# A change to a kernel

A Trainium2 kernel in raw Bass. Each change is traced through the code before it is run; then its result is given, and at the end why.

## The inputs

From the reference program:

~~~python
D_MODEL = 1024
BATCH = 1
SEQ = 2048
DEPTH = 1
EPS = 1e-6
GLA_HEADS = 4
GLA_DK = 48
GLA_DV = 96
GLA_QK_WIDTH = GLA_HEADS * GLA_DK
GLA_WIDTH = GLA_HEADS * GLA_DV
GLA_RANK = 16
GLA_GATE_NORM = 16.0
GLA_CHUNK = 64
FOX_HEADS = 6
FOX_DH = 64
FOX_WIDTH = FOX_HEADS * FOX_DH
FOX_BLOCK = 128
MEM_LEN = 256
MEM_HEADS = 4
MEM_DH = 64
MEM_WIDTH = MEM_HEADS * MEM_DH
MIX_WIDTH = GLA_WIDTH + FOX_WIDTH + MEM_WIDTH
IN_SPLITS = (GLA_QK_WIDTH, GLA_QK_WIDTH, GLA_WIDTH, GLA_RANK, GLA_WIDTH,
             FOX_WIDTH, FOX_WIDTH, FOX_WIDTH, FOX_HEADS, FOX_WIDTH,
             MEM_WIDTH, MEM_WIDTH)
IN_COLS = sum(IN_SPLITS)
kernel_name = "hymba_gla_fox_memory_block"
_drawn_inputs = setup_inputs
def setup_inputs(seed: int = 0) -> dict:
    key = jax.random.key(seed)
    ks = jax.random.split(key, 14)
    f32 = jnp.float32
    nrm = lambda k, s: jax.random.normal(k, s, f32)
    return {
        "x": nrm(ks[0], (BATCH, SEQ, D_MODEL)),
        "mem": nrm(ks[1], (BATCH, MEM_LEN, D_MODEL)),
        "norm_g": 1.0 + 0.02 * nrm(ks[2], (DEPTH, D_MODEL)),
        "w_in": nrm(ks[3], (DEPTH, D_MODEL, IN_COLS)) * D_MODEL ** -0.5,
        "w_alpha_up": nrm(ks[4], (DEPTH, GLA_RANK, GLA_QK_WIDTH)) * GLA_RANK ** -0.5,
        "b_alpha": 0.1 * nrm(ks[5], (DEPTH, GLA_QK_WIDTH)),
        "b_forget": 2.0 + 0.5 * nrm(ks[6], (DEPTH, FOX_HEADS)),
        "gla_norm_g": 1.0 + 0.02 * nrm(ks[7], (DEPTH, GLA_DV)),
        "mem_norm_g": 1.0 + 0.02 * nrm(ks[8], (DEPTH, D_MODEL)),
        "w_mem_kv": nrm(ks[9], (DEPTH, D_MODEL, 2 * MEM_WIDTH)) * D_MODEL ** -0.5,
        "w_out": nrm(ks[10], (DEPTH, MIX_WIDTH, D_MODEL)) * MIX_WIDTH ** -0.5,
        "final_norm_g": 1.0 + 0.02 * nrm(ks[11], (D_MODEL,)),
    }
def setup_inputs(seed=0):
    import zlib
    import numpy as np
    out = dict(_drawn_inputs(seed))
    spreads = {}
    factors = {'norm_g': 3.728,
     'b_alpha': 3.483,
     'gla_norm_g': 8.0,
     'mem_norm_g': 8.0,
     'final_norm_g': 2.829}
    for name, (base, spread) in spreads.items():
        noise = np.random.default_rng([zlib.crc32(name.encode()), seed]).standard_normal(out[name].shape)
        drawn = base * np.exp(spread * noise) if base else spread * noise
        out[name] = __import__('jax').numpy.asarray(drawn.astype(out[name].dtype))
    for name, factor in factors.items():
        out[name] = (out[name] * factor).astype(out[name].dtype)
    return out
~~~

## The kernel

This version passes the check below. Parts that the changes do not touch are left out, as marked.

~~~python
import concourse.bass as bass
from concourse import mybir
from contextlib import ExitStack
F32 = mybir.dt.float32
F32R = mybir.dt.float32r
BF16 = mybir.dt.bfloat16
ALU = mybir.AluOpType
ACT = mybir.ActivationFunctionType
AX = mybir.AxisListType
P = 128
D = 1024
T = 2048
M = 256
KT = D // P
TT = T // P
EPS = 1e-6
CH = 512
NCH = T // CH
GLA_H, GLA_DK, GLA_DV, GLA_R, GLA_C, GLA_GATE = 4, 48, 96, 16, 64, 16.0
FOX_H, DH = 6, 64
MEM_H = 4
MIX_T = 8
TOK_C = FOX_H * DH + FOX_H + GLA_R
FGLR = FOX_H + GLA_R
NSPLIT, NGATE, NRAW = 8, 8, 6
NCOL = NSPLIT + NGATE + NRAW
# ... lines 27 to 29 left out
HI, LO = 0, 1
PASSES = [(HI, HI), (HI, LO), (LO, HI)]
class Scratch:
    def __init__(self, nc):
        def dram(name, shape, dt):
            return nc.dram_tensor(name, shape, dt).ap()
        self.split = dram("scr_split", [NSPLIT, 2, P, T], F32)
        self.gates = dram("scr_gates", [NGATE, P, T], F32)
        self.raw = dram("scr_raw", [NRAW * P, T], F32)
        self.fox_v = dram("scr_fox_v", [FOX_H, P, TT, 2 * DH], F32)
        self.mem_k = dram("scr_mem_k", [2, 2, P, M], F32)
        self.mem_v = dram("scr_mem_v", [MEM_H, P, 2, 2 * DH], F32)
        self.lr = dram("scr_lr", [GLA_R, T], F32)
        self.gla_b = dram("scr_gla_b", [64 + GLA_DK, 2, T], F32)
        self.crow = dram("scr_crow", [4, FOX_H, T], F32)
        self.mix = dram("scr_mix", [TT, P, MIX_T, P], F32)
class Pools:
    def __init__(self, nc, ctx, tag, clears=False):
        self.nc, self.ctx, self.tag = nc, ctx, tag
        self.cleared = [] if clears else None
        if clears:
            ctx.callback(self.clear)
    def clear(self):
        self.nc.clear_and_free_semaphores(self.cleared)
        self.nc.all_engine_barrier()
    def sb(self, name, shape, dt=F32, side="left"):
        return self.ctx.enter_context(self.nc.sbuf_tensor(f"{self.tag}_{name}", shape, dt, side=side))
    def ps(self, name, shape, dt=F32):
        return self.ctx.enter_context(self.nc.psum_tensor(f"{self.tag}_{name}", shape, dt))
    def sem(self, name):
        if self.cleared is None:
            return self.ctx.enter_context(self.nc.semaphore(f"{self.tag}_{name}"))
        sem = self.nc.alloc_semaphore(f"{self.tag}_{name}")
        self.cleared.append(sem)
        return sem
class Constants:
    MADE = 9
    def __init__(self, nc, ctx):
        k = Pools(nc, ctx, "all")
        self.ident = k.sb("ident", [P, P])
        self.ident_b = k.sb("ident_b", [P, P], BF16)
        self.fox_mask = k.sb("fox_mask", [P, P], BF16)
        self.gla_mask = k.sb("gla_mask", [P, 4, P])
        self.made = k.sem("made")
    def make(self, pool):
        made, fox_mask, gla_mask = self.made, self.fox_mask, self.gla_mask
# ... lines 76 to 90 left out
def memory_keys_values(nc, scr, consts, tokens, mem, mem_norm_g, w_mem_kv):
    ident = consts.ident
    MT = M // P
# ... lines 94 to 96 left out
    ctx = ExitStack()
    with ctx:
# ... lines 99 to 105 left out
        ss, ms, rstd, half = (k.sb(n, [P, MT]) for n in ("ss", "ms", "rstd", "half"))
        tps = [k.ps(f"tps{i}", [P, 4, P]) for i in range(2)]
        kps, vps = k.ps("kps", [P, MT, M]), k.ps("vps", [P, MT, M])
        x_loaded0, x_loaded1, g_loaded, w_loaded0, w_loaded1, filled, squared, mean_done, rstd_done, normed = map(
            k.sem, "x_loaded0 x_loaded1 g_loaded w_loaded0 w_loaded1 filled squared mean_done rstd_done normed".split())
        transposed, hi_done, lo_done, w_hi, w_lo, k_done, v_done, ev_hi, ev_lo, stored = map(
            k.sem, "transposed hi_done lo_done w_hi w_lo k_done v_done ev_hi ev_lo stored".split())
# ... lines 113 to 117 left out
        with nc.Block() as block:
# ... lines 119 to 213 left out
            def _(pe):
# ... lines 215 to 233 left out
                for t in range(MT):
                    for kk in range(KT):
                        for n, (a, b) in enumerate(PASSES):
                            mm = nc.tensor.matmul(vps[:, t, :], xT[a][:, kk, t * P:(t + 1) * P],
                                                  wp[b][:, kk, M:2 * M],
                                                  start=(kk == 0 and n == 0), stop=(kk == KT - 1 and n == 2))
# ... lines 240 to 251 stand in the diff
        self.w = [r.sb(f"w{i}", [P, KT, TOK_C], F32R, side="right") for i in (HI, LO)]
        self.slot = [[k.sb(f"slot{s}{i}", [P, KT, P], F32R) for i in (HI, LO)] for s in range(2)]
        self.cols_loaded = [k.sem(f"cols_loaded{s}") for s in range(2)]
        k = Pools(nc, ctx_steps, "tok", clears=True)
        self.tps = [k.ps(f"tps{c}", [P, 4, P]) for c in range(2)]
        self.junk = k.ps("junk", [P, 2 * CH])
        (self.g_loaded, self.w_hi, self.w_lo, self.squared, self.mean_done, self.rstd_done, self.normed,
         self.transposed, self.hi_done, self.lo_done) = map(
            k.sem, "g_loaded w_hi w_lo squared mean_done rstd_done normed transposed hi_done lo_done".split())
        self.x_loaded = [k.sem(f"x_loaded{s}") for s in range(2)]
        self.w_loaded = [k.sem(f"w_loaded{s}") for s in range(self.RAW)]
    def first_loads(self, sp):
        for t in range(2):
            sp.dma_start(self.xin[t][:, :], self.x_t[t]).then_inc(self.x_loaded[t], 16)
            if t == 0:
                sp.dma_start(self.g[:, :], self.norm_g[0].partition_broadcast(P)).then_inc(self.g_loaded, 16)
        for kk in range(KT):
            if kk >= self.RAW:
                sp.wait_ge(self.w_lo, kk - self.RAW + 1)
            sp.dma_start(self.w_raw[kk % self.RAW][:, :], self.w_tok[:, kk, :]
                         ).then_inc(self.w_loaded[kk % self.RAW], 16)
# ... lines 273 to 298 left out
    def transposes(self, pe, h, s, first=False):
# ... lines 300 to 324 left out
    ctx = ExitStack()
# ... lines 326 to 436 left out
class ColumnUnits:
    KINDS = ["raw"] * NRAW + ["gate"] * NGATE + ["split"] * NSPLIT
    FIRST_SPLIT = NRAW + NGATE
    UNITS = NCOL * NCH
# ... lines 441 to 443 left out
    TURNS = MEM_H * NCH
# ... lines 445 to 451 left out
    def sent_before(cls, u):
        return 16 * sum(cls.sends(i) for i in range(u % 2, u, 2))
    @classmethod
    def turn_at(cls, u, lag):
        t = u - cls.M0 - lag
        return t if 0 <= t < cls.TURNS else None
    @classmethod
# ... lines 459 to 465 stand in the diff
    NS = CU.STEPS
    HB = 64
    KR = HB + GLA_DK
    W2 = 2 * GLA_DV
    GV = GLA_H * GLA_DV
    RING = 4
    PAIRS = 2
    QKW = GLA_H * GLA_DK
# ... lines 474 to 476 left out
    QT, MB = CH // P, M // P
    MSCALE = DH ** -0.5
    turns = [(2 * r + e, g) for r in range(MEM_H // 2) for g in range(NCH) for e in range(2)]
    ctx = ExitStack()
    with ctx:
# ... lines 482 to 484 left out
        stage = [[k.sb(f"stage{s}{i}", [P, CH]) for i in (HI, LO)] for s in range(2)]
# ... lines 486 to 505 left out
        with gla_ctx:
# ... lines 507 to 516 left out
            on, mx = kg.sb("on", [P, GV]), [kg.sb(f"mx{s}", [P, 3, P]) for s in range(2)]
            kps, aps, ops, ots = (kg.ps(n, [P, CH]) for n in ("kps", "aps", "ops", "ots"))
# ... lines 519 to 522 left out
        prob = [k.sb(f"prob{s}", [P, QT, M]) for s in range(2)]
        mgate, low, o = k.sb("mgate", [P, CH]), k.sb("low", [P, CH]), k.sb("o", [P, CH])
        pT = [[k.sb(f"pT{j}{i}", [P, CH], F32R) for i in (HI, LO)] for j in range(MB)]
        om = k.sb("om", [P, CH])
# ... lines 527 to 535 stand in the diff
            k.sem, ("pads w_loaded gn_loaded lr_loaded kept z_done z_abs z_min z_exp z_ln la_done b_done "
                    "b_stored cleared").split())
        (in_loaded0, in_loaded1, v_loaded0, v_loaded1, gate_loaded0, gate_loaded1, tail_done, ep_done, em_done, ee_done, vT_done, v_copied,
         qd_done, qpad_done, k_decayed, prep_done, kT_done, attn_done, kv_done, o_done, oT_done, k_copied, masked,
         state_done, squared, ms_done, rstd_done, on_done, gate_ready, mixed, mix_stored0,
         mix_stored1) = map(
            k.sem, ("in_loaded0 in_loaded1 v_loaded0 v_loaded1 gate_loaded0 gate_loaded1 tail_done ep_done em_done ee_done vT_done v_copied "
                    "qd_done qpad_done k_decayed prep_done kT_done attn_done kv_done o_done oT_done k_copied masked "
# ... lines 544 to 559 stand in the diff
        CLEARS = 4 + 1 + RING * PAIRS
        raw = scr.raw.rearrange("(j p) t -> j p t", p=P)
        with nc.Block() as block:
            @block.sync
            def _(sp):
                def load_inputs(n):
                    s, cols = n % 2, slice(n * P, (n + 1) * P)
# ... lines 567 to 580 left out
                def load_values(n):
                    if n >= 2:
                        sp.wait_ge(vT_done, n - 1)
                    src = scr.raw[2 * QKW:2 * QKW + GV, n * P:(n + 1) * P].rearrange("(j p) t -> p j t", p=P)
                    sp.dma_start(vc[n % 2][:, :, :], src).then_inc(v_loaded[n % 2], 16)
# ... lines 586 to 623 left out
                def load_queries(t):
                    h, g = turns[t]
                    if t >= 2:
                        sp.wait_ge(m_scored, 2 * (t - 1))
                    for i in (HI, LO):
                        sp.dma_start(mq[t % 2][half(i), :].bitcast(F32),
                                     scr.split[h // 2, i, half(h % 2), g * CH:(g + 1) * CH]).then_inc(mq_loaded[t % 2], 16)
                def load_memory_gate(n):
                    h, g = turns[2 * n]
                    if n:
                        sp.wait_ge(m_gated, n)
                    else:
                        sp.wait_ge(mixed, NS)
                    sp.dma_start(mgate[:, :], scr.gates[6 + h // 2, :, g * CH:(g + 1) * CH]).then_inc(m_gate_loaded, 16)
                def store_memory_mix(n):
                    h, g = turns[2 * n]
# ... lines 640 to 645 stand in the diff
                        c = (2 * p + e) * GLA_DK
                        sp.dma_start(wup[p][:, HB * e:HB * e + GLA_DK], w_alpha_up[0, :, c:c + GLA_DK]
                                     ).then_inc(w_loaded, 16)
                        sp.dma_start(bup[p][HB * e:HB * e + GLA_DK, :],
                                     b_alpha[0:1, c:c + GLA_DK].rearrange("a n -> n a")).then_inc(w_loaded, 16)
# ... lines 651 to 657 left out
                for u in range(CU.UNITS):
# ... lines 659 to 693 left out
                    if t is not None and t + 2 < CU.TURNS:
                        load_queries(t + 2)
                    t = CU.turn_at(u, 2)
                    if t is not None and t % 2 == 1:
# ... lines 698 to 709 stand in the diff
# ... lines 710 to 1130 left out
            def _(pool):
                def split(j):
                    s = j % 2
                    pool.wait_ge(cols_loaded[s], 16 * (j // 2 + 1))
                    if j >= 2:
                        pool.wait_ge(projected, NCH * (j - 1))
                    nc.gpsimd.tensor_scalar(w[s][HI][:, :, :], w_raw[s][:, :, :], 1.0, 1.0, ALU.mult, ALU.mult
                                            ).then_inc(w_hi, 1)
                    pool.wait_ge(w_hi, j + 1)
                    nc.gpsimd.tensor_tensor(w[s][LO][:, :, :], w_raw[s][:, :, :], w[s][HI][:, :, :].bitcast(F32),
                                            ALU.subtract).then_inc(w_lo, 1)
# ... lines 1142 to 1188 left out
                def decayed_keys(n):
# ... lines 1190 to 1199 left out
                    pool.wait_ge(k_decayed, 2 * n + 2)
# ... lines 1201 to 1206 stand in the diff
                    pool.wait_ge(rstd_done, NS)
                    for h in range(MEM_H):
                        pool.memset(mkb[h][half(1), :].bitcast(F32), 0.0).then_inc(m_filled, 1)
                    pool.wait_ge(m_filled, MEM_H)
                def memory_norm(t):
                    pool.wait_ge(m_inverted, t + 1)
                    for i in range(QT):
                        nc.gpsimd.tensor_scalar(prob[t % 2][:, i, :], prob[t % 2][:, i, :], rinv[t % 2][:, i:i + 1], 1.0,
                                                ALU.mult, ALU.mult).then_inc(m_normed, 1)
# ... lines 1216 to 1230 left out
                for u in range(CU.UNITS):
# ... lines 1232 to 1237 left out
                    if n is not None:
                        if half_step == 0:
                            if n >= 1:
                                rstds(n - 1)
                            if 0 <= n < NS:
                                gates(n)
                        else:
                            if 0 <= n + 1 < NS:
# ... lines 1246 to 1251 stand in the diff
                    t = CU.turn_at(u, -2)
                    if t is not None:
                        memory_norm(t)
class Ring:
    def __init__(self, it, per):
# ... lines 1257 to 1355 stand in the diff
        rsum = [k.sb(f"rsum{b}", [P, CH // P]) for b in range(2)]
        rinv = [k.sb(f"rinv{b}", [P, CH // P]) for b in range(2)]
        gate = [k.sb(f"gate{b}", [DH, CH]) for b in range(2)]
        low = k.sb("low", [DH, CH])
# ... lines 1360 to 1362 left out
        sps = [k.ps(f"sps{b}", [P, CH]) for b in range(2)]
        tps = [k.ps(f"tps{b}", [P, CH]) for b in range(3)]
        ops = [k.ps(f"ops{b}", [P, CH]) for b in range(2)]
# ... lines 1366 to 1370 left out
        gate_loaded, stored = (gate_loaded0, gate_loaded1), (stored0, stored1)
        n_scores = sum(len(list(score_units(*t))) for t in turns)
        n_keys = sum(len(list(key_units(*t))) for t in turns)
        n_turns = len(turns)
        def at_turn(t):
            return (sum(len(list(score_units(*x))) for x in turns[:t]),
                    sum(len(list(key_units(*x))) for x in turns[:t]))
        def plan(t, last):
            units = list(key_units(*turns[t]))
# ... lines 1380 to 1392 stand in the diff
            round_(ROUNDS - 1, True)
        with nc.Block() as block:
            @block.sync
# ... lines 1396 to 1417 stand in the diff
                            load_gate(r, t + 2)
                        elif not last:
                            load_gate(r + 1, t + 2 - n_turns)
# ... lines 1421 to 1431 stand in the diff
            @block.tensor
            def _(pe):
                def round_(r, last, prologue=False):
                    S, K, G, E = Ring(r, n_scores), Ring(r, n_keys), Ring(r, n_turns), Ring(r, QT * n_turns)
# ... lines 1436 to 1457 stand in the diff
                        pe.wait_ge(pt_lo, K.at(n - 2 if n >= 3 else 0))
                        for i in range(i0, QT):
                            if q0:
                                pe.wait_ge(expd, E.at(QT * t + i + 1))
# ... lines 1462 to 1464 left out
                    def weigh(u, n, t, first, last):
                        e, g, j, i0 = u
                        if first:
                            pe.wait_ge(added, G.at(max(t - 1, 0)))
                        for i in (HI, LO):
                            if i == HI:
# ... lines 1471 to 1477 stand in the diff
                    def spread_sums(t):
# ... lines 1479 to 1508 left out
            def _(act):
# ... lines 1510 to 1516 stand in the diff
                                             accum_out=rsum[t % 2][:, i:i + 1]).then_inc(expd, 1)
                    def pt_high(u, n):
                        e, g, j, i0 = u
                        act.wait_ge(transposed, K.at(n + 1))
                        act.wait_ge(weighed, K.at(max(n - PT + 1, 0)))
# ... lines 1522 to 1534 left out
                    for t in range(n_turns):
                        k0 = at_turn(t)[1]
                        for m, (u, _, tiles) in enumerate(plan(t, last)[1]):
                            pt_high(u, k0 + m)
                            for i in tiles:
                                exponentials(t + 1, i)
# ... lines 1541 to 1546 stand in the diff
            def _(dve):
                def round_(r, last, prologue=False):
                    S, K, G, E = Ring(r, n_scores), Ring(r, n_keys), Ring(r, n_turns), Ring(r, QT * n_turns)
                    def negate(u, n, t):
# ... lines 1551 to 1553 left out
                            dve.wait_ge(transposed, K.at(at_turn(t - 1)[1]))
# ... lines 1555 to 1561 stand in the diff
                    def pt_low(u, n):
                        e, g, j, i0 = u
# ... lines 1564 to 1567 left out
                    def invert(t):
                        dve.wait_ge(expd, E.at(QT * (t + 1)))
# ... lines 1570 to 1580 left out
                    for t in range(n_turns):
                        k0, s1 = at_turn(t)[1], at_turn(t + 1)[0]
                        ahead, steps = plan(t, last)
                        invert(t)
                        for m, (u, made, _) in enumerate(steps):
                            for a in made:
                                negate(ahead[a], s1 + a, t + 1)
                            pt_low(u, k0 + m)
# ... lines 1589 to 1602 stand in the diff
                        b = t % 2
                        pool.wait_ge(gate_loaded[b], 16 * (r * (n_turns // 2) + t // 2 + 1))
# ... lines 1605 to 1609 left out
                        pool.wait_ge(stored[b], 16 * (r * (n_turns // 2) + t // 2))
# ... lines 1611 to 1620 left out
    def __init__(self, nc, ctx, w_out, final_norm_g):
        self.w_out, self.final_norm_g = w_out, final_norm_g
        k = Pools(nc, ctx, "outw")
        self.g = k.sb("g", [P, D])
        self.raw = [k.sb(f"raw{s}", [P, D]) for s in range(self.RAW)]
        self.loaded, self.g_loaded = [k.sem(f"loaded{s}") for s in range(self.RAW)], k.sem("g_loaded")
# ... lines 1627 to 1629 left out
    def first_loads(self, sp):
        for kk in range(self.RAW):
            self.load(sp, kk)
        sp.dma_start(self.g[:, :], self.final_norm_g.rearrange("(a d) -> a d", a=1)[0].partition_broadcast(P)
                     ).then_inc(self.g_loaded, 16)
def project_out(nc, scr, out, x, weights):
# ... lines 1636 to 1639 left out
    ctx = ExitStack()
    with ctx:
        k = Pools(nc, ctx, "out")
        w = [k.sb(f"w{i}", [P, MIX_T, D], F32R) for i in (HI, LO)]
        mix = [[k.sb(f"mix{s}{i}", [P, MIX_T, P], F32R) for i in (HI, LO)] for s in range(2)]
        mix_raw = [k.sb(f"mixraw{s}", [P, MIX_T, P]) for s in range(2)]
        xin, y, o = ([k.sb(f"{n}{s}", [P, D]) for s in range(2)] for n in ("x", "y", "o"))
# ... lines 1647 to 1654 left out
        x_loaded, stored = (x_loaded0, x_loaded1), (stored0, stored1)
        with nc.Block() as block:
# ... lines 1657 to 1739 left out
            def _(act):
# ... lines 1741 to 1763 left out
                for s in range(2):
                    act.wait_ge(stored[s], 16 * (TT // 2))
def hymba_block(nc, out, x, mem, norm_g, w_cols, w_tok, w_alpha_up, b_alpha, b_forget, gla_norm_g, mem_norm_g,
                w_mem_kv, w_out, final_norm_g):
    scr = Scratch(nc)
    ctx = ExitStack()
# ... lines 1770 to 1790 stand in the diff
# ... lines 1791 to 1816 left out
~~~

## The check

Each version is built for the chip and then run in the instruction-level simulator with its race detector on. The run must end, and the outputs must be finite and agree with the reference within bounds. A version can fail by a data race, a semaphore race, a deadlock, NaN or inf, wrong values, a read of memory that it has not written, or a refusal by the build. The simulator fills memory that was never written with NaN and refuses most reads of bytes that still belong to an earlier tile.

## Change 1, to the kernel above

~~~diff
--- before.py
+++ after.py
@@ -240,12 +240,12 @@
                     mm.then_inc(v_done, 1)
 class TokenStage:
     RAW = 4
-    def __init__(self, nc, ctx, ctx_steps, scr, ident, x, norm_g, w_tok):
+    def __init__(self, nc, ctx, ctx_steps, scr, ident, x, norm_g, w_tok, opening):
         self.nc, self.scr, self.ident, self.norm_g, self.w_tok = nc, scr, ident, norm_g, w_tok
         self.x_t = x[0].rearrange("(t p) d -> t p d", p=P)
         k, r = Pools(nc, ctx, "tok"), Pools(nc, ctx_steps, "tok")
         self.g = r.sb("g", [P, D], side="right")
-        self.xin = [k.sb(f"xin{s}", [P, D]) for s in range(2)]
+        self.xin = opening.raw_weights
         self.xn = r.sb("xn", [P, D], side="right")
         self.ssq, self.mean, self.rstd, self.half = (r.sb(n, [P, 1], side="right") for n in ("ssq", "mean", "rstd", "half"))
         self.w_raw = [r.sb(f"wraw{s}", [P, TOK_C], side="right") for s in range(self.RAW)]
@@ -459,7 +459,7 @@
     def step_at(cls, u):
         n, half = divmod(u - cls.G0, 2)
         return (n, half) if -2 <= n <= cls.STEPS else (None, half)
-def columns_and_linear_attention(nc, scr, ident, gla_mask, tk, hT, fglr, w_cols, b_forget, w_alpha_up, b_alpha,
+def columns_and_linear_attention(nc, scr, ident, gla_mask, opening, tk, hT, fglr, w_cols, b_forget, w_alpha_up, b_alpha,
                                  gla_norm_g):
     CU = ColumnUnits
     R = 8
@@ -527,9 +527,9 @@
         mx2 = k.sb("mx2", [P, QT])
         nm, rsum, rinv = ([k.sb(f"{n}{s}", [P, QT]) for s in range(2)] for n in ("nm", "rsum", "rinv"))
         sps, mtps, mops = ([k.ps(f"{n}{s}", [P, CH]) for s in range(2)] for n in ("sps", "mtps", "mops"))
-        (w_hi, w_lo, projected, hi_done, evacuated, stored0, stored1, bias_loaded, rows_t, rows_copied, act_rows,
+        (w_hi, w_lo, projected, hi_done, evacuated, bias_loaded, rows_t, rows_copied, act_rows,
          dve_rows, pool_rows, rows_stored) = map(
-            k.sem, ("w_hi w_lo projected hi_done evacuated stored0 stored1 bias_loaded rows_t rows_copied act_rows "
+            k.sem, ("w_hi w_lo projected hi_done evacuated bias_loaded rows_t rows_copied act_rows "
                     "dve_rows pool_rows rows_stored").split())
         (pads, w_loaded, gn_loaded, lr_loaded, kept, z_done, z_abs, z_min, z_exp, z_ln, la_done, b_done,
          b_stored, cleared) = map(
@@ -544,16 +544,14 @@
                     "state_done squared ms_done rstd_done on_done gate_ready mixed mix_stored0 "
                     "mix_stored1").split())
         (kv_loaded0, kv_loaded1, mq_loaded0, mq_loaded1, m_filled, m_scored, m_reduced, m_maxed, m_expd, m_inverted,
-         m_normed, m_transposed, m_pt_hi, m_pt_lo, m_weighed, m_low, m_added, m_gate_loaded, m_gated,
-         m_stored) = map(
+         m_normed, m_transposed, m_pt_hi, m_pt_lo, m_weighed, m_low, m_added, m_gate_loaded, m_gated) = map(
             k.sem, ("kv_loaded0 kv_loaded1 mq_loaded0 mq_loaded1 m_filled m_scored m_reduced m_maxed m_expd m_inverted "
-                    "m_normed m_transposed m_pt_hi m_pt_lo m_weighed m_low m_added m_gate_loaded m_gated "
-                    "m_stored").split())
+                    "m_normed m_transposed m_pt_hi m_pt_lo m_weighed m_low m_added m_gate_loaded m_gated").split())
         kv_loaded, mq_loaded = (kv_loaded0, kv_loaded1), (mq_loaded0, mq_loaded1)
         KV_DMAS = 16 * (4 + 5)
         def half(e):
             return slice(DH * e, DH * (e + 1))
-        cols_loaded, stored = tk.cols_loaded, (stored0, stored1)
+        cols_loaded, stored, m_stored = tk.cols_loaded, opening.stored, opening.memory_stored
         in_loaded, v_loaded, gate_loaded = (in_loaded0, in_loaded1), (v_loaded0, v_loaded1), (gate_loaded0, gate_loaded1)
         mix_stored = (mix_stored0, mix_stored1)
         IN_DMAS = 16 * 5
@@ -640,6 +638,29 @@
                     sp.wait_ge(m_gated, n + 1)
                     sp.dma_start(scr.mix[4 * g:4 * g + 4, :, 6 + h // 2, :].rearrange("a p t -> p a t"),
                                  om[:, :].rearrange("p (a t) -> p a t", t=P)).then_inc(m_stored, 16)
+                def open_first_head(n):
+                    def send(dst, src):
+                        sp.dma_start(dst.bitcast(F32), src).then_inc(opening.loaded, 16)
+                    def split(tile, part):
+                        return scr.split[tile, part, half(0), 0:CH]
+                    qa, qb, ka, kb = (opening.part(x) for x in ("qa", "qb", "ka", "kb"))
+                    if n == 0:
+                        sp.wait_ge(opening.filled, 2)
+                        sp.wait_ge(stored[0], CU.sent_before(NCH * (CU.FIRST_SPLIT + 5) + 2))
+                        send(qa[half(0), :], split(2, HI))
+                        send(qa[half(1), :], split(2, LO))
+                    elif n == 1:
+                        send(ka[half(0), :], split(5, LO))
+                        send(ka[half(1), :], split(5, HI))
+                    elif n == 2:
+                        send(qb[half(0), :], split(2, HI))
+                        send(kb[half(0), :], split(5, HI))
+                    elif n == 3:
+                        sp.wait_ge(rows_stored, 80)
+                        send(qb[DH + 2:DH + 4, :], scr.crow[0:2, 0, 0:CH])
+                        send(kb[DH:DH + 2, :], scr.crow[2:4, 0, 0:CH])
+                    else:
+                        send(opening.values(), scr.fox_v[0, :, 0:4, :])
                 sp.wait_ge(pads, 2 * PAIRS)
                 for p in range(PAIRS):
                     for e in range(2):
@@ -698,12 +719,13 @@
                         store_memory_mix(t // 2)
                         if t + 1 < CU.TURNS:
                             load_memory_gate(t // 2 + 1)
+                    if u >= CU.UNITS - 5:
+                        open_first_head(u - CU.UNITS + 5)
                     store_unit(u)
                 store_memory_mix(CU.TURNS // 2 - 1)
                 for s in range(2):
-                    sp.wait_ge(stored[s], CU.sent_before(CU.UNITS + s))
                     sp.wait_ge(mix_stored[s], 16 * (NS // 2))
-                sp.wait_ge(m_stored, 8 * CU.TURNS)
+                sp.wait_ge(opening.loaded, 16 * Opening.LOADS)
             @block.tensor
             def _(pe):
                 def decay_logits(g):
@@ -1201,6 +1223,15 @@
                     nc.gpsimd.tensor_copy(dec[n % 2][:, :, :].rearrange("r p n -> r (p n)").unsqueeze(2),
                                           ep[:, :, :].rearrange("r p (n c) -> r (p n) c", c=GLA_C)[:, :, GLA_C - 1:GLA_C]
                                           ).then_inc(prep_done, 1)
+                def fill_opening():
+                    pool.wait_ge(w_lo, NCOL)
+                    pool.wait_ge(m_normed, QT * (CU.turn_at(CU.UNITS - 7, -2) + 1))
+                    qb, kb = opening.part("qb"), opening.part("kb")
+                    pool.memset(kb[half(1), :].bitcast(F32), 0.0).then_inc(opening.zeroed, 1)
+                    pool.memset(qb[half(1), :].bitcast(F32), 1.0).then_inc(opening.filled, 1)
+                    pool.wait_ge(opening.zeroed, 1)
+                    pool.memset(kb[DH:DH + 4, :].bitcast(F32), 1.0).then_inc(opening.filled, 1)
+                    pool.wait_ge(opening.filled, 2)
                 def clear_keys():
                     pool.wait_ge(o_done, NS)
                     pool.wait_ge(gate_ready, 3 * NS)
@@ -1246,6 +1277,8 @@
                                 decayed_keys(n + 1)
                     if u == CU.M0 - 4:
                         clear_keys()
+                    if u == CU.UNITS - 6:
+                        fill_opening()
                     t = CU.turn_at(u, 1)
                     if t is not None and t % 2 == 1:
                         memory_output(t // 2)
@@ -1257,99 +1290,99 @@
         self.it, self.per = it, per
     def at(self, n):
         return self.it * self.per + n
-class FirstHead:
-    def __init__(self, nc, ctx, scr, fox, e=0):
-        self.scr, self.fox, self.e = scr, fox, e
-        k = Pools(nc, ctx, f"{'fox' if fox else 'att'}{e}")
-        W = T if fox else M
-        self.qa = k.sb("qa", [P, T], F32R)
-        self.qb = k.sb("qb", [P, T], F32R) if fox else self.qa
-        self.ka, self.kb = k.sb("ka", [P, W], F32R), k.sb("kb", [P, W], F32R)
-        self.v = k.sb("v", [P, W // P, 2 * DH], F32R)
+class Opening:
+    TILES = ("qa", "qb", "ka", "kb", "v")
+    LOADS = 9
+    def __init__(self, nc, ctx):
+        k = Pools(nc, ctx, "open")
+        base = nc.sbuf_base
+        self.tile = k.sb("tile", [P, len(self.TILES), CH], F32R)
+        self.zeroed, self.filled, self.loaded = k.sem("zeroed"), k.sem("filled"), k.sem("loaded")
+        self.raw_weights = [nc.alloc_sbuf_tensor_at(f"open_raw{s}", [P, D], F32, offset=base + 4 * D * s) for s in range(2)]
+        self.stored, self.memory_stored = [k.sem(f"stored{s}") for s in range(2)], k.sem("memory_stored")
+    def part(self, name):
+        return self.tile[:, self.TILES.index(name), :]
+    def values(self):
+        return self.part("v").rearrange("p (b c) -> p b c", c=2 * DH)
+class Head:
+    def __init__(self, nc, ctx, scr, e, opening=None):
+        self.scr, self.e, self.opening = scr, e, opening
+        k = Pools(nc, ctx, f"fox{e}")
+        self.n0 = 0 if opening is None else 1
+        self.tiles = {n: k.sb(n, [P, T - CH * self.n0], F32R) for n in ("qa", "qb", "ka", "kb")}
+        self.v = k.sb("v", [P, TT - 4 * self.n0, 2 * DH], F32R)
         self.zeroed, self.filled = k.sem("zeroed"), k.sem("filled")
-        self.pieces = 1 if e else NCH
-        self.loaded = [k.sem(f"loaded{g}") for g in range(self.pieces)]
-    FILLS = property(lambda self: 2 if self.fox else 1)
-    def loads_of(self, g):
-        return 9 if self.fox else 6 if g == 0 else 2
-    def first_fill(self, eng):
-        low = slice(DH, P)
-        if self.fox:
-            eng.memset(self.kb[low, :].bitcast(F32), 0.0).then_inc(self.zeroed, 1)
-            eng.memset(self.qb[low, :].bitcast(F32), 1.0).then_inc(self.filled, 1)
-            eng.wait_ge(self.zeroed, 1)
-            eng.memset(self.kb[DH:DH + 4, :].bitcast(F32), 1.0).then_inc(self.filled, 1)
-        else:
-            eng.memset(self.kb[low, :].bitcast(F32), 0.0).then_inc(self.filled, 1)
-    def first_loads(self, sp):
-        sp.wait_ge(self.filled, self.FILLS)
-        for g in range(self.pieces):
-            self.load_qk(sp, 0, g)
-            self.load_v(sp, 0, g)
-    def send(self, sp, g, dst, src):
-        sp.dma_start(dst.bitcast(F32), src).then_inc(self.loaded[g], 16)
-    def load_v(self, sp, r, g):
-        head, v, scr = bass.ds(2 * r + self.e, 1), self.v, self.scr
-        if self.fox:
-            n = TT // self.pieces
-            blocks = slice(n * g, n * (g + 1))
-            self.send(sp, g, v[:, blocks, :], scr.fox_v[head, :, blocks, :].rearrange("a p b c -> (a p) b c"))
-        elif g == 0:
-            self.send(sp, g, v[:, :, :], scr.mem_v[head].rearrange("a p b c -> (a p) b c"))
-    def load_qk(self, sp, r, g):
-        scr, fox, e, qa, qb, ka, kb = self.scr, self.fox, self.e, self.qa, self.qb, self.ka, self.kb
-        qt = r + (2 if fox else 0)
-        rows = slice(DH * e, DH * (e + 1))
-        top, bottom = slice(0, DH), slice(DH, P)
-        w = T // self.pieces
-        cols = slice(w * g, w * (g + 1))
-        def part(tile, i):
-            return scr.split[bass.ds(tile, 1), i, rows, cols].rearrange("a p t -> (a p) t")
-        loads = [(qa[top, cols], part(qt, HI)), (qa[bottom, cols], part(qt, LO))]
-        if fox:
-            head = bass.ds(2 * r + e, 1)
-            loads += [(ka[top, cols], part(r + 5, LO)), (ka[bottom, cols], part(r + 5, HI)),
-                      (qb[top, cols], part(qt, HI)), (kb[top, cols], part(r + 5, HI)),
-                      (qb[DH + 2:DH + 4, cols], scr.crow[0:2, head, cols].rearrange("i a t -> (i a) t")),
-                      (kb[DH:DH + 2, cols], scr.crow[2:4, head, cols].rearrange("i a t -> (i a) t"))]
-        elif g == 0:
-            def key(i):
-                return scr.mem_k[bass.ds(r, 1), i, rows, :].rearrange("a p t -> (a p) t")
-            loads += [(ka[top, :], key(LO)), (ka[bottom, :], key(HI)), (kb[top, :], key(HI))]
-        for dst, src in loads:
-            self.send(sp, g, dst, src)
-def softmax_attention(nc, scr, ident, ident_b, mask, first, opening, next_stages):
-    fox = first.fox
-    tag = "fox" if fox else "att"
-    W = T if fox else M
-    NB = W // P
+        self.loaded = [k.sem("loaded")] if opening is None else (
+            [opening.loaded] + [k.sem(f"loaded{g}") for g in range(1, NCH)])
+    def cols(self, name, c0, n=1):
+        if c0 < self.n0:
+            return self.opening.part(name)
+        return self.tiles[name][:, (c0 - self.n0) * CH:(c0 - self.n0 + n) * CH]
+    def values(self, c0, n=1):
+        if c0 < self.n0:
+            return self.opening.values()
+        return self.v[:, 4 * (c0 - self.n0):4 * (c0 - self.n0 + n), :]
+    def value(self, j):
+        return self.values(j // 4)[:, j % 4, :]
+    def fill(self, eng, c0, n):
+        zeroed, filled, before = self.zeroed, self.filled, c0 - self.n0
+        kb, qb = self.cols("kb", c0, n), self.cols("qb", c0, n)
+        eng.memset(kb[DH:P, :].bitcast(F32), 0.0).then_inc(zeroed, 1)
+        eng.memset(qb[DH:P, :].bitcast(F32), 1.0).then_inc(filled, 1)
+        eng.wait_ge(zeroed, before + 1)
+        eng.memset(kb[DH:DH + 4, :].bitcast(F32), 1.0).then_inc(filled, 1)
+    def send(self, eng, piece, dst, src):
+        eng.dma_start(dst.bitcast(F32), src).then_inc(self.loaded[piece], 16)
+    def source(self, tile, part, c0, n):
+        rows = slice(DH * self.e, DH * (self.e + 1))
+        return self.scr.split[bass.ds(tile, 1), part, rows, c0 * CH:(c0 + n) * CH].rearrange("a p t -> (a p) t")
+    def load_queries(self, eng, r, piece, c0, n=1):
+        qa = self.cols("qa", c0, n)
+        self.send(eng, piece, qa[0:DH, :], self.source(r + 2, HI, c0, n))
+        self.send(eng, piece, qa[DH:P, :], self.source(r + 2, LO, c0, n))
+    def load_keys(self, eng, r, piece, c0, n=1):
+        ka = self.cols("ka", c0, n)
+        self.send(eng, piece, ka[0:DH, :], self.source(r + 5, LO, c0, n))
+        self.send(eng, piece, ka[DH:P, :], self.source(r + 5, HI, c0, n))
+    def load_high(self, eng, r, piece, c0, n=1):
+        self.send(eng, piece, self.cols("qb", c0, n)[0:DH, :], self.source(r + 2, HI, c0, n))
+        self.send(eng, piece, self.cols("kb", c0, n)[0:DH, :], self.source(r + 5, HI, c0, n))
+    def load_sums(self, eng, r, piece, c0, n=1):
+        head, cols = bass.ds(2 * r + self.e, 1), slice(c0 * CH, (c0 + n) * CH)
+        self.send(eng, piece, self.cols("qb", c0, n)[DH + 2:DH + 4, :],
+                  self.scr.crow[0:2, head, cols].rearrange("i a t -> (i a) t"))
+        self.send(eng, piece, self.cols("kb", c0, n)[DH:DH + 2, :],
+                  self.scr.crow[2:4, head, cols].rearrange("i a t -> (i a) t"))
+    def load_values(self, eng, r, piece, c0, n=1):
+        self.send(eng, piece, self.values(c0, n),
+                  self.scr.fox_v[bass.ds(2 * r + self.e, 1), :, 4 * c0:4 * (c0 + n), :].rearrange("a p b c -> (a p) b c"))
+    def load_qk(self, eng, r, piece, c0, n=1):
+        self.load_queries(eng, r, piece, c0, n)
+        self.load_keys(eng, r, piece, c0, n)
+        self.load_high(eng, r, piece, c0, n)
+        self.load_sums(eng, r, piece, c0, n)
+def forgetting_attention(nc, scr, ident, ident_b, mask, opening, first, weights_out):
     NG = T // CH
-    ROUNDS = (FOX_H if fox else MEM_H) // 2
+    ROUNDS = FOX_H // 2
     SCALE = DH ** -0.5
     QT = CH // P
     PT = 4
-    DEPTH = PT - 1 if fox else PT - 3
-    AUX = DH
+    DEPTH = PT - 1
     def score_units(hd, g):
         for i in range(CH // P):
-            if fox:
-                for c in range(g + 1):
-                    yield hd, g, i, c, CH if c < g else P * (i + 1)
-            else:
-                yield hd, g, i, 0, W
+            for c in range(g + 1):
+                yield hd, g, i, c, CH if c < g else P * (i + 1)
     def key_units(hd, g):
-        for j in range(4 * (g + 1) if fox else NB):
-            yield hd, g, j, max(0, j - 4 * g) if fox else 0
+        for j in range(4 * (g + 1)):
+            yield hd, g, j, max(0, j - 4 * g)
     turns = [(0, g) for g in range(NG)] + [(1, g) for g in reversed(range(NG))]
-    keys_of = lambda g: CH * (g + 1) if fox else W
+    keys_of = lambda g: CH * (g + 1)
     ctx = ExitStack()
     with ctx:
-        k = Pools(nc, ctx, tag)
-        second = FirstHead(nc, ctx, scr, fox, e=1)
+        k = Pools(nc, ctx, "fox")
+        second = Head(nc, ctx, scr, 1)
         heads = (first, second)
-        qa, qb, ka, kb, v = ([getter(x) for x in heads] for getter in (
-            lambda x: x.qa, lambda x: x.qb, lambda x: x.ka, lambda x: x.kb, lambda x: x.v))
-        prob = [k.sb(f"prob{b}", [P, QT, W]) for b in range(2)]
+        prob = [k.sb(f"prob{b}", [P, QT, T]) for b in range(2)]
         pT = [[k.sb(f"pT{b}{i}", [P, CH], F32R) for i in (HI, LO)] for b in range(PT)]
         nmax = [k.sb(f"nmax{b}", [P, CH // P, 4]) for b in range(2)]
         nm = [k.sb(f"nm{b}", [P, CH // P]) for b in range(2)]
@@ -1380,13 +1413,13 @@
             ahead = [] if last and t + 1 == n_turns else list(score_units(*turns[(t + 1) % n_turns]))
             done, tiles, out = 0, 0, []
             for m in range(len(units)):
-                upto = min(len(ahead), -(-len(ahead) * (m + 1) * (4 if fox else 3) // (3 * len(units))))
-                ready = (done if fox and m + 1 < len(units) else upto) * QT // len(ahead) if ahead else 0
+                upto = min(len(ahead), -(-len(ahead) * (m + 1) * 4 // (3 * len(units))))
+                ready = (done if m + 1 < len(units) else upto) * QT // len(ahead) if ahead else 0
                 out.append((units[m], list(range(done, upto)), list(range(tiles, ready))))
                 done, tiles = upto, ready
             return ahead, out
         def ends(t, m):
-            return t >= 1 and m == (3 if fox else 1)
+            return t >= 1 and m == 3
         def rounds(eng, round_):
             with eng.Fori(0, ROUNDS - 1) as r:
                 round_(r, False)
@@ -1396,22 +1429,34 @@
             def _(sp):
                 def load_gate(r, t):
                     e, g = turns[t]
-                    src = scr.gates[bass.ds(r + (3 if fox else 6), 1), DH * e:DH * (e + 1), g * CH:(g + 1) * CH]
+                    src = scr.gates[bass.ds(r + 3, 1), DH * e:DH * (e + 1), g * CH:(g + 1) * CH]
                     sp.dma_start(gate[t % 2][:, :], src.rearrange("a p t -> (a p) t")).then_inc(gate_loaded[t % 2], 16)
-                for head in opening[:1]:
-                    head.first_loads(sp)
+                for s in range(2):
+                    sp.wait_ge(opening.stored[s], ColumnUnits.sent_before(NCH * (ColumnUnits.FIRST_SPLIT + 6) + s))
+                first.load_queries(sp, 0, 1, 1)
+                first.load_keys(sp, 0, 1, 1)
+                first.load_values(sp, 0, 1, 1)
                 load_gate(0, 0)
+                for g in range(2, NCH):
+                    first.load_queries(sp, 0, g, g)
+                    first.load_keys(sp, 0, g, g)
+                    first.load_high(sp, 0, g, g)
+                    sp.wait_ge(first.filled, 2 * g)
+                    first.load_sums(sp, 0, g, g)
+                    first.load_values(sp, 0, g, g)
                 load_gate(0, 1)
-                second.first_loads(sp)
-                for head in opening[1:]:
-                    head.first_loads(sp)
-                for stage in next_stages:
-                    stage.first_loads(sp)
+                sp.wait_ge(second.filled, 2)
+                second.load_qk(sp, 0, 0, 0, NCH)
+                second.load_values(sp, 0, 0, 0, NCH)
+                weights_out.first_loads(sp)
+                for s in range(2):
+                    sp.wait_ge(opening.stored[s], ColumnUnits.sent_before(ColumnUnits.UNITS + s))
+                sp.wait_ge(opening.memory_stored, 8 * ColumnUnits.TURNS)
                 def round_(r, last):
                     for t, (e, g) in enumerate(turns):
                         sp.wait_ge(gated, r * n_turns + t + 1)
                         sp.sem_inc(sp_goes, 1)
-                        dst = scr.mix[4 * g:4 * g + 4, DH * e:DH * (e + 1), bass.ds(r + (3 if fox else 6), 1), :]
+                        dst = scr.mix[4 * g:4 * g + 4, DH * e:DH * (e + 1), bass.ds(r + 3, 1), :]
                         sp.dma_start(dst.rearrange("a p b t -> p a (b t)"),
                                      om[t % 2][:, :].rearrange("p (a t) -> p a t", t=P)).then_inc(stored[t % 2], 16)
                         if t + 2 < n_turns:
@@ -1421,11 +1466,17 @@
                         if not last and t + 2 in (n_turns // 2, n_turns):
                             sp.wait_ge(scored, r * n_scores + at_turn(t + 2)[0])
                             sp.sem_inc(sp_goes, 1)
-                            for piece in range(heads[e].pieces):
-                                heads[e].load_qk(sp, r + 1, piece)
+                            if e == 0:
+                                for g in range(NCH):
+                                    first.load_qk(sp, r + 1, g, g)
+                            else:
+                                second.load_qk(sp, r + 1, 0, 0, NCH)
                         if not last and t + 1 in (n_turns // 2, n_turns):
-                            for piece in range(heads[e].pieces):
-                                heads[e].load_v(sp, r + 1, piece)
+                            if e == 0:
+                                for g in range(NCH):
+                                    first.load_values(sp, r + 1, g, g)
+                            else:
+                                second.load_values(sp, r + 1, 0, 0, NCH)
                 rounds(sp, round_)
                 for b in range(2):
                     sp.wait_ge(stored[b], 8 * ROUNDS * n_turns)
@@ -1436,22 +1487,20 @@
                     def scores(u, n):
                         e, g, i, c, w = u
                         if i == 0 and c == 0 and e == 0:
-                            pe.wait_ge(first.loaded[g], (r + 1 + n // n_scores) * 16 * first.loads_of(g))
+                            pe.wait_ge(first.loaded[g], (r + 1 + n // n_scores) * 16 * Opening.LOADS)
                         if n == n_scores // 2:
-                            pe.wait_ge(second.loaded[0], (r + 1) * 16 * second.loads_of(0))
+                            pe.wait_ge(second.loaded[0], (r + 1) * 16 * Opening.LOADS)
                         if n >= 2:
                             pe.wait_ge(negated, S.at(n - 1))
-                        qcols = slice((4 * g + i) * P, (4 * g + i + 1) * P)
                         wide = max(w, 2 * P)
-                        kcols = slice(c * CH, c * CH + wide)
-                        diagonal = fox and c == g
-                        nc.tensor.matmul(sps[n % 2][:, 0:wide], qa[e][:, qcols], ka[e][:, kcols],
-                                         start=True, stop=False)
+                        qa, qb = (heads[e].cols(x, g)[:, i * P:(i + 1) * P] for x in ("qa", "qb"))
+                        ka, kb = (heads[e].cols(x, c)[:, 0:wide] for x in ("ka", "kb"))
+                        diagonal = c == g
+                        nc.tensor.matmul(sps[n % 2][:, 0:wide], qa, ka, start=True, stop=False)
                         if diagonal:
                             nc.tensor.matmul(sps[n % 2][:, w - P:w], ident_b[:, :], mask[:, :],
                                              start=False, stop=False, skip_group_check=True)
-                        mm = nc.tensor.matmul(sps[n % 2][:, 0:wide], qb[e][:, qcols], kb[e][:, kcols],
-                                              start=False, stop=True)
+                        mm = nc.tensor.matmul(sps[n % 2][:, 0:wide], qb, kb, start=False, stop=True)
                         mm.then_inc(scored, 1)
                     def transposes(u, n, t, q0):
                         e, g, j, i0 = u
@@ -1471,7 +1520,7 @@
                                 pe.wait_ge(pt_hi, K.at(n + 1))
                             else:
                                 pe.wait_ge(pt_lo, K.at(n + 1))
-                            mm = nc.tensor.matmul(ops[t % 2][:, i0 * P:CH], v[e][:, j, :], pT[n % PT][i][:, i0 * P:CH],
+                            mm = nc.tensor.matmul(ops[t % 2][:, i0 * P:CH], heads[e].value(j), pT[n % PT][i][:, i0 * P:CH],
                                                   start=(first and i == HI), stop=(last and i == LO),
                                                   skip_group_check=True)
                         mm.then_inc(weighed, 1)
@@ -1510,7 +1559,7 @@
                 def round_(r, last, prologue=False):
                     K, G, E = Ring(r, n_keys), Ring(r, n_turns), Ring(r, QT * n_turns)
                     def exponentials(t, i):
-                        w = keys_of(turns[t % n_turns][1]) - (CH - P * (i + 1) if fox else 0)
+                        w = keys_of(turns[t % n_turns][1]) - (CH - P * (i + 1))
                         act.wait_ge(maxed, E.at(QT * t + i + 1))
                         nc.scalar.activation(prob[t % 2][:, i, 0:w], prob[t % 2][:, i, 0:w], ACT.Exp,
                                              bias=nm[t % 2][:, i:i + 1], scale=-1.0,
@@ -1541,6 +1590,9 @@
                             if ends(t, m):
                                 low_half(t - 1)
                     low_half(n_turns - 1)
+                first.load_high(act, 0, 1, 1)
+                act.wait_ge(first.filled, 2)
+                first.load_sums(act, 0, 1, 1)
                 round_(0, False, prologue=True)
                 rounds(act, round_)
             @block.vector
@@ -1555,7 +1607,7 @@
                         nc.vector.tensor_scalar(prob[t % 2][:, i, c * CH:c * CH + w], sps[n % 2][:, 0:w], -SCALE, None,
                                                 ALU.mult, ALU.min, accum_out=nmax[t % 2][:, i, c:c + 1]
                                                 ).then_inc(negated, 1)
-                        if c == (g if fox else 0):
+                        if c == g:
                             dve.wait_ge(negated, S.at(n + 1))
                             nc.vector.tensor_reduce(nm[t % 2][:, i:i + 1], nmax[t % 2][:, i, 0:c + 1], AX.X, ALU.min
                                                     ).then_inc(maxed, 1)
@@ -1589,14 +1641,15 @@
                             if ends(t, m):
                                 add(t - 1)
                     add(n_turns - 1)
-                for head in opening:
-                    head.first_fill(nc.vector)
                 round_(0, False, prologue=True)
                 rounds(dve, round_)
             @block.gpsimd
             def _(pool):
-                second.first_fill(pool)
-                pool.wait_ge(second.filled, second.FILLS)
+                for g in range(1, NCH):
+                    first.fill(pool, g, 1)
+                second.fill(pool, 0, NCH)
+                pool.wait_ge(first.filled, 2 * (NCH - 1))
+                pool.wait_ge(second.filled, 2)
                 def round_(r, last):
                     G = Ring(r, n_turns)
                     def gated_output(t):
@@ -1770,21 +1823,22 @@
     with ctx:
         consts = Constants(nc, ctx)
         ident, ident_b, fox_mask, gla_mask = consts.ident, consts.ident_b, consts.fox_mask, consts.gla_mask
+        opening = Opening(nc, ctx)
         h_ctx = ExitStack()
         with h_ctx:
             steps_ctx = ExitStack()
             with steps_ctx:
-                tokens = TokenStage(nc, h_ctx, steps_ctx, scr, ident, x, norm_g, w_tok)
+                tokens = TokenStage(nc, h_ctx, steps_ctx, scr, ident, x, norm_g, w_tok, opening)
                 memory_keys_values(nc, scr, consts, tokens, mem, mem_norm_g, w_mem_kv)
                 kh = Pools(nc, h_ctx, "h")
                 hT = [kh.sb(f"T{i}", [P, KT, T], F32R) for i in (HI, LO)]
                 fglr = kh.sb("fglr", [P, TT, FGLR])
                 project_tokens(nc, scr, tokens, hT, fglr, w_cols)
-            columns_and_linear_attention(nc, scr, ident, gla_mask, tokens, hT, fglr, w_cols, b_forget, w_alpha_up,
-                                         b_alpha, gla_norm_g)
+            columns_and_linear_attention(nc, scr, ident, gla_mask, opening, tokens, hT, fglr, w_cols, b_forget,
+                                         w_alpha_up, b_alpha, gla_norm_g)
         weights_out = OutWeights(nc, ctx, w_out, final_norm_g)
-        fox_head = FirstHead(nc, ctx, scr, fox=True)
-        softmax_attention(nc, scr, ident, ident_b, fox_mask, fox_head, (fox_head,), (weights_out,))
+        head = Head(nc, ctx, scr, 0, opening)
+        forgetting_attention(nc, scr, ident, ident_b, fox_mask, opening, head, weights_out)
         project_out(nc, scr, out, x, weights_out)
 _OUTS = [((1, T, D), "float32")]
 def laid_out(inputs):
~~~

### Trace

1. Hunks in order.
 - `TokenStage` takes `opening`; `xin` becomes `opening.raw_weights`.
 - `columns_and_linear_attention` takes `opening`. `stored0/1` and `m_stored` become `opening.stored` and `opening.memory_stored`.
 - SP gains `open_first_head(n)` for the last five units. The final waits on `stored` and `m_stored` go, and one on `opening.loaded` comes.
 - Pool gains `fill_opening` at `u == CU.UNITS - 6`.
 - `FirstHead` becomes `Opening` plus `Head`. `softmax_attention` becomes `forgetting_attention`.
 - The fox stage's SP loads, its two ACT loads, Pool fills instead of DVE fills, and PE operands through `cols`/`value`.
 - `hymba_block` allocates `Opening` outermost.

2. Bytes of `Opening`. The tile is 5 x 512 x 4 = 10240 bytes per partition. `raw_weights` are 4096 bytes each at base and base+4096, ending at 8192: they cover qa, qb, ka, kb and not v. The base follows 512 + 256 + 256 + 2048 = 3072 bytes, an aligned sum. Two names share bytes, so every raw use must end before the head writes.

3. Does `fill_opening` overwrite raw weights still being read? It does `pool.wait_ge(w_lo, NCOL)`. `split(j)` raises `w_lo` once in its last read of `w_raw[s]`, after waiting for `w_hi`. At 22 all splits are complete. The DMAs into qa and ka come after `sp.wait_ge(opening.filled, 2)`, which follows that wait. If `w_raw` is `tk.xin` (binding left out), this closes it.

4. Can those waits hang? NCH=4, NCOL=22, UNITS=88, so the fill is at u=82 and SP's wait at u=83. Column 21 is units 84 to 87; `split(21)` needs `projected >= 80`, which unit 79 supplies. The split's call line is left out, but it must precede unit 84 on a pipelined loop. `m_normed`: the last mix store stands after the SP loop while t=13 is stored inside it with lag 2, so M0+17 >= 88 and M0+15 <= 87, giving M0 of 71 or 72. With 72, `turn_at(81,-2)` is 11 and the wait is 48, exactly the norms Pool issued through u=81. With 71 it is 12 and 52, also already issued. Neither gives None.

5. Fill values. kb rows 64-127 become 0, then after `zeroed` rows 64-67 become 1; qb rows 64-127 become 1. Loads put sums in qb 66-67 and kb 64-65. This is the same layout as the removed `first_fill`. All rows 0-63 are loaded for qb and kb, all 128 for qa and ka, and v takes 4 x 128 columns. Nothing stays unwritten.

6. Counts of `opening.loaded`: 2+2+2+2+1 = 9 DMAs, 144, which is `16 * Opening.LOADS`. PE waits `(r+1+...) * 144`, and `load_qk` (8) plus `load_values` (1) adds 144 each round. Piece 1: SP sends 2+2+1, ACT sends 2+2, nine again. Pieces 2 and 3 send nine from SP. The second head sends nine.

7. DRAM order of the opening's sources. Query tile 2, g=0, is unit 64; key tile 5, g=0, is unit 76. The wait is `sent_before(78)`, even units through 76. For the sums, `rows_stored >= 80` is five DMAs; the producer lines are left out, and `crow` has no later printed writer. `fox_v` belongs to the token columns (TOK_C holds FOX_H*DH), stored in an earlier stage.

8. Fox stage sources. SP waits `sent_before(80)` and `sent_before(81)`, units through 79, covering tiles 2 and 5 for every g. Gate tile 3 is a gate column below unit 56. Could later stores fill these counts instead of earlier ones? Stage slots alternate by parity, and a slot's refill needs its previous store finished, so stores of different units of one parity do not overlap on their semaphore (the refill wait itself is left out).

9. ACT issues `first.load_high(act, 0, 1, 1)` with no wait on `stored`. Does it read unfinished data? Its sources are units 65 and 77. Refilling stage slot 1 for unit 79 requires store 77 complete, and the stage end joins the engines. The sums were waited on by SP before that join. The suspicion does not survive.

10. Pool fills the first head. For g=1,2,3, `before` is 0,1,2, so `zeroed` waits 1,2,3. `filled` reaches 2,4,6; SP waits 4 at g=2 and 6 at g=3, ACT waits 2 for g=1. The high loads issued before the fill touch rows 0-63 only, disjoint from the memset rows. The second head's wait of 2 matches.

11. Indices. `cols(name, 0)` on the first head gives the opening part, and c=1..3 gives tile columns 0..1535. `wide` is at most 512, so no key slice leaves one chunk. `value(j)` picks block j%4 of chunk j//4. The second head has n0=0 and full tiles.

12. Removed waits: stores of units 86 and 87 may still read `stage`, and the last memory store may read `om`, when those allocations end. Left stack before that stage: 3072 + 10240 + slots 16384 + hT 131072 + fglr 1408 = 162176, so `stage` lies at or above that. The heads end far lower (about 105 KB if four output raw tiles precede them), so early fills and head loads miss it. `prob[1]` can reach it, written by DVE in turn 1. That turn needs `first.loaded[1]`, partly from SP loads issued behind those stores. The Trainium skill's DMA page says that within one engine's queue a later completion guarantees an earlier descriptor finished reading, and these are reads of SBUF. That covers `stage` when both use all 16 engines. For `om` against `gate` or `pT`, the exact addresses depend on lines left out, so it stays a residual risk.

13. End of stores: SP waits both full `stored` counts and `memory_stored >= 128`, eight stores of 16, before the rounds. Later stages and round 1 loads follow. Space: the fox stage keeps its total (10240 + 30720 against 40960), and the column stage grows by 2048 net.

14. Forecast: counts, fills and sources agree. The riskiest new access is reuse of stage memory while the last stores drain, closed for `stage` by queue read order behind `first.loaded[1]` and left slightly open for `om`. A data race there would be the first failure; a pass is likelier.

Verdict before the run: it passes the check (chance of passing: 70 in 100).

### Result

The version failed with a data race.

~~~text
RaceCondition: Single-core race (core 0)
WRITE(fox_pT00) without proper synchronization with prior op READ(cg_stage10) that updates open_stored1 to 944, but this WRITE only waited on open_stored1 >= 928. The prior op is SDMA packets on HWDGE queue of SP (qSPDynamicHW) engines 0,1,2,3,4,5,6,7,8,9,10,11,12,13,14,15 (#413 on engine 0).
Prior Instruction I-1672 :  SP DMACopy wait:S[cg_evacuated]>=88 out=[dt.float32@scr_split_set+3671552:[[2048, 128], [1, 512]]] in=[dt.float32@cg_stage10_set:[[512, 128], [1, 512]]] queue=qSPDynamicHW mode=Copy oob_is_err=True cce_op=AluOpType.bypass single_packet=False ant_dge_precooked=True  update:S[open_stored1]+=16
Current Instruction I-10336 : ACT Activation wait:S[fox_weighed]>=R[Activation_tmp_10330] out=[dt.float32r@fox_pT00_set:[[512, 128], [1, 512]]] in=[dt.float32@fox_tps0_set:[[512, 128], [1, 512]], 0, 1, 0] func=ActivationFunctionType.Copy  update:S[fox_pt_hi]++1
~~~

## Trying a fix

The ACT write of fox_pT00 reuses bytes that the DMA of store I-1672 reads from cg_stage10. That store waits for evacuated 88, so it belongs to unit 87, and it raises open_stored1 to 944; the writer is ordered only after 928. The change removed SP's full stored and m_stored waits at the column stage's end and repeated them in the fox block on SP alone. ACT and DVE have no such wait, and turn 0 scores use operands loaded before the stage end. Loads issued before that store do not order its reads. A repair must order every fox writer of reused SBUF behind both stored totals and memory_stored. ACT and DVE need direct waits; SP's must precede load_gate(0, 0), since gate may likewise reuse om. Pool's gated output follows that gate.

~~~diff
--- before.py
+++ after.py
@@ -1421,4 +1421,8 @@
         def ends(t, m):
             return t >= 1 and m == 3
+        def previous_stores(eng):
+            for s in range(2):
+                eng.wait_ge(opening.stored[s], ColumnUnits.sent_before(ColumnUnits.UNITS + s))
+            eng.wait_ge(opening.memory_stored, 8 * ColumnUnits.TURNS)
         def rounds(eng, round_):
             with eng.Fori(0, ROUNDS - 1) as r:
@@ -1437,4 +1441,5 @@
                 first.load_keys(sp, 0, 1, 1)
                 first.load_values(sp, 0, 1, 1)
+                previous_stores(sp)
                 load_gate(0, 0)
                 for g in range(2, NCH):
@@ -1450,7 +1455,4 @@
                 second.load_values(sp, 0, 0, 0, NCH)
                 weights_out.first_loads(sp)
-                for s in range(2):
-                    sp.wait_ge(opening.stored[s], ColumnUnits.sent_before(ColumnUnits.UNITS + s))
-                sp.wait_ge(opening.memory_stored, 8 * ColumnUnits.TURNS)
                 def round_(r, last):
                     for t, (e, g) in enumerate(turns):
@@ -1594,4 +1596,5 @@
                 act.wait_ge(first.filled, 2)
                 first.load_sums(act, 0, 1, 1)
+                previous_stores(act)
                 round_(0, False, prologue=True)
                 rounds(act, round_)
@@ -1642,4 +1645,5 @@
                                 add(t - 1)
                     add(n_turns - 1)
+                previous_stores(dve)
                 round_(0, False, prologue=True)
                 rounds(dve, round_)
~~~

ACT and DVE now pass both final stored counts and memory_stored 128 before their first fox computation, and SP before its first gate load. All these stores are already issued when the stage ends, so the waits cannot deadlock, and no allocation or count changes. The early loads and Pool fills stay ahead of the waits; likely they lie below the stage memory. The main risk is a different hazard later in the fox stage, hidden so far because the run stopped at its first pT write. Chance of passing: 77 in 100.

The patched version passed the check.

The pass confirms that the added order removes the reported race; the patched version was not run on a chip. It cures the fault but adds more order than shown necessary: ACT and DVE lose the prologue's overlap with draining stores, and SP delays chunks 2 and 3. The cause's "SP's must precede `load_gate(0, 0)`" is unproven: it guesses at left-out addresses. Its "every fox writer" and its direct wait for DVE are also more than the message shows: the passing patch leaves SP's first loads, ACT's loads and Pool's fills ahead of the waits. That those lie below `stage` rests on the number of output raw tiles, which is left out. Neither that move nor the DVE waits were tested alone.

## Why change 1 failed

An engine may overwrite bytes that a DMA reads only after something orders it behind those reads; a wait for the DMA's full completion count gives that order. Before change 1, SP took the full counts before the engines joined at the end of the column stage, so those waits covered all of them. A chip is exposed too: the Trainium skill's DMA page makes the completion semaphore the kernel author's ordering, and a late store would send pT bytes to `scr_split`.

The trace in hindsight. Step 12 went wrong. It saw the removed waits but, beside the early fills and head loads, tested only `prob[1]` against `stage`, and weighed `pT` only against `om`. Its closure for `stage`, which step 14 calls "queue read order behind `first.loaded[1]`", does not reach this write. `key_units(0, 0)` gives j = 0 to 3, all in chunk 0, so the first `pt_high` needs no data counted by `first.loaded[1]`; the order of PE's calls is left out, so nothing shown puts that wait first. The order within one queue of one DMA engine is real, but it helps this ACT writer only if it waits for later loads on every engine that the store uses. The message shows that this writer is ordered only behind 928, so it has no such order.

The printed order `open_first_head(...)` then `store_unit(u)` shows that `opening.loaded` does not help either.

Step 12's sum, with three output raw tiles, shows the danger: about 101 KB plus two `prob` tiles of 32768 bytes puts `pT` near 167 KB, above its floor of 162176 for `stage`.

Step 13 listed SP's full waits "before the rounds" without asking whether ACT receives them. Step 14 repeats the false closure, though it names a data race from undrained stores as the likeliest failure.

To carry over. When a stage-end wait on DMA stores moves into the next stage, trace the first write of each tile that can reuse the source bytes, on every engine. A wait that only SP executes protects only work that depends on something SP does after it.
